# A change to a kernel

A Trainium2 kernel in raw Bass. Each change is traced through the code before it is run; then its result is given, and at the end why.

## The inputs

From the reference program:

~~~python
D_MODEL = 1024
BATCH = 1
SEQ = 256
DEPTH = 2
N_EVEN = (DEPTH + 1) // 2
N_ODD = DEPTH // 2
DN_ALPHA = (2.0 * DEPTH) ** 0.25
DN_BETA = (8.0 * DEPTH) ** -0.25
LN_EPS = 1e-5
NEG = -1e30
Q_BLOCK = 128
GM_WIDTH = D_MODEL // 2
GM_GROUPS = 4
GM_GROUP_DIM = GM_WIDTH // GM_GROUPS
GM_CHUNK = 128
MLA_HEADS = 8
MLA_NOPE = 64
MLA_ROPE = 32
MLA_V = 64
MLA_Q_RANK = D_MODEL // 4
MLA_KV_RANK = D_MODEL // 8
ROPE_BASE = 10000.0
AB_IN = 2 * GM_WIDTH + MLA_Q_RANK + MLA_KV_RANK + MLA_ROPE
AB_MIX = GM_WIDTH + MLA_HEADS * MLA_V
AB_SPLITS = (GM_WIDTH, 2 * GM_WIDTH, 2 * GM_WIDTH + MLA_Q_RANK,
             2 * GM_WIDTH + MLA_Q_RANK + MLA_KV_RANK)
NSA_HEADS = 16
NSA_GROUPS = 2
NSA_HPG = NSA_HEADS // NSA_GROUPS
NSA_DH = 64
NSA_CMP_LEN = 32
NSA_CMP_STRIDE = 16
NSA_CMP_HIDDEN = 256
NSA_SEL_LEN = 64
NSA_TOPK = 8
NSA_SEL_QBLOCK = 64
NSA_WINDOW = 512
NSA_BRANCHES = 3
NSA_KV = NSA_GROUPS * NSA_DH
C_MIX = NSA_HEADS * NSA_DH
NSA_FORCE = 1e4
MOE_GROUPS = 4
def setup_inputs(seed=0):
    out = dict(first_inputs(seed))
    for name, value in second_inputs(seed + 1).items():
        if name != "x":
            out[name + "_2"] = value
    return out
def setup_inputs(seed=0):
    import zlib
    import numpy as np
    out = dict(_drawn_inputs(seed))
    spreads = {}
    factors = {'ab_gm_ln_b': 7.038,
     'ab_mla_q_norm': 5.566,
     'ab_mla_kv_norm': 3.625,
     'c_cmp_pos': 3.972,
     'c_gate_b': 5.108,
     'moe_b_rg': 5.027,
     'moe_b_re': 5.488,
     'norm_mix_2': 7.652,
     'norm_ffn_2': 3.483,
     'attn_q_norm_2': 8.0,
     'attn_k_norm_2': 8.0,
     'moe_b_rg_2': 7.678,
     'moe_b_re_2': 6.547,
     'final_norm_2': 2.834}
    for name, (base, spread) in spreads.items():
        noise = np.random.default_rng([zlib.crc32(name.encode()), seed]).standard_normal(out[name].shape)
        drawn = base * np.exp(spread * noise) if base else spread * noise
        out[name] = __import__('jax').numpy.asarray(drawn.astype(out[name].dtype))
    for name, factor in factors.items():
        out[name] = (out[name] * factor).astype(out[name].dtype)
    return out
~~~

## The kernel

This version passes the check below. Parts that the changes do not touch are left out, as marked.

~~~python
from contextlib import ExitStack
import numpy as np
import concourse.bass as bass
from concourse import mybir
F32 = mybir.dt.float32
I32 = mybir.dt.int32
ALU = mybir.AluOpType
ACT = mybir.ActivationFunctionType
AX = mybir.AxisListType
P = 128
D = 1024
TOK = 256
TT = TOK // P
# ... lines 14 to 20 left out
NE = NG * EPG
CAP = 32
SIDE = P // CAP
ROUNDS = NE // SIDE
MAXPASS = TOK // CAP
START = 1
# ... lines 27 to 30 left out
FN1, FN2 = D // 4, D // 2
ALPHA = (2.0 * 2) ** 0.25
# ... lines 33 to 35 left out
    def __init__(self, kind, layer, fn=0):
        self.kind, self.layer, self.fn = kind, layer, fn
        self.slot0 = 0
        self.moe = 0
# ... lines 40 to 56 left out
def rows_before(moe, g):
    return sum(len(ns) for m in MOD_ROWS for h, ns in MOD_ROWS[m].items() if (m, h) < (moe, g))
class Place:
    def __init__(self, slot, use, after):
        self.slot, self.use, self.after = slot, use, after
def ring_places(plan):
    places = []
    last = {}
    uses = [0] * DEEP
    for ph in plan:
# ... lines 67 to 83 left out
def build_model(nc, a, out, plan):
    at = ring_places(plan)
    with ExitStack() as ctx:
        def sb(name, shape, dt=F32):
            return ctx.enter_context(nc.sbuf_tensor(name, shape, dt))
        def sem(name):
            return ctx.enter_context(nc.semaphore(name))
        ring = sb("ring", [P, RING, SLOT])
        X = sb("X", [P, TT, D])
        XT = sb("XT", [P, KC, TOK])
        HM = sb("HM", [P, TT, D])
        gain = sb("gain", [P, D])
        shift = sb("shift", [P, D])
        mod = sb("mod", [P, 6 * D])
        mod_rows = sb("mod_rows", [P, 512])
        select = sb("select", [P, 16])
        early_rows = sb("early", [P, D])
        raw = sb("raw", [P, 2 * KC])
        rope = sb("rope", [P, TT * 64])
        hgain = sb("hgain", [P, 2, 64])
        work = sb("work", [P, 11248])
        wr = sb("wr", [P, KC, 4 + NE])
# ... lines 106 to 112 stand in the diff
        iota_i = sb("iota_i", [P, CAP], I32)
        thresh = sb("thresh", [P, MAXPASS - 1])
        stat = sb("stat", [P, 64])
        half = sb("half", [P, 64])
        extra_f = sb("extra_f", [P, 4])
        extra_i = sb("extra_i", [1, 4, 2], I32)
        acc = ctx.enter_context(nc.psum_tensor("acc", [P, TT, D], F32))
        pa = ctx.enter_context(nc.psum_tensor("pa", [P, 2, 512], F32))
        pb = ctx.enter_context(nc.psum_tensor("pb", [P, 2, 512], F32))
        x_loaded = sem("x_loaded")
        select_loaded = sem("select_loaded")
        consts = sem("consts")
        full = [sem(f"slot{i}_full") for i in range(DEEP)]
        freed = sem("slot_freed")
        h_ready = sem("h_ready")
# ... lines 128 to 131 left out
        squared = sem("squared")
        x_ready = sem("x_ready")
        tile_squares = sem("tile_squares")
# ... lines 135 to 137 left out
        var_ready = sem("var_ready")
# ... lines 139 to 141 left out
        result_ready = sem("result_ready")
        out_done = sem("out_done")
        phase_done = sem("phase_done")
        S = {}
# ... lines 146 to 149 left out
        class Link:
            def __init__(self, eng, s):
                self.eng, self.s, self.n = eng, s, 0
            def __call__(self, ins):
                self.n += 1
                ins.then_inc(self.s, 1)
                self.eng.wait_ge(self.s, self.n)
# ... lines 157 to 159 left out
        def slot_wait(eng, q):
            eng.wait_ge(full[at[q].slot], FILL * at[q].use)
# ... lines 162 to 184 left out
        def source(ph):
            return X if ph.kind in ("ab", "nsa") or (ph.kind == "moe" and ph.fn == FN1) else HM
# ... lines 187 to 190 left out
        def input_wait(eng, ph, t=TT - 1):
            if ph.h == 0:
                eng.wait_ge(x_loaded, 16)
                eng.wait_ge(consts, CONSTS)
            else:
                eng.wait_ge(h_ready, TT * (ph.h - 1) + t + 1)
        def transpose_tensor(pe, src, ph=None):
# ... lines 198 to 204 left out
        def transpose_scalar(act, n, dst):
            act.wait_ge(xt_ps, 2 * n + 1)
            nc.scalar.copy(dst[:, :, 0:P], by_chunk(pa)).then_inc(xt_ready, 1)
# ... lines 208 to 210 left out
        def gain_pool(pool, n, g, b=None):
            if n:
                pool.wait_ge(ln_used, n)
            if b is None:
                pool.dma_start(gain[:, :], g.partition_broadcast(P)).then_inc(ln_loaded, 32)
                return
            pool.dma_start(gain[:, :], g.partition_broadcast(P)).then_inc(ln_loaded, 16)
            pool.dma_start(shift[:, :], b.partition_broadcast(P)).then_inc(ln_loaded, 16)
# ... lines 219 to 225 left out
        def pow_pool(pool, cols, eps=None, own=None):
            n = served.next()
            if own is None:
                pool.wait_ge(var_ready, varied.next())
            else:
                pool.wait_ge(tile_squares, own)
            x = stat[:, cols]
            if eps is not None:
                nc.gpsimd.tensor_scalar(x, x, eps, None, ALU.add).then_inc(eps_added, 1)
                pool.wait_ge(eps_added, n)
            else:
                pool.sem_inc(eps_added, 1)
            nc.gpsimd.tensor_tensor(x, x, half[:, 0:cols.stop - cols.start], ALU.pow).then_inc(rstd_ready, 1)
        def tile_pows(pool, eps):
            for t in range(TT):
# ... lines 241 to 266 stand in the diff
            nc.scalar.activation(to, x, ACT.Square, scale=float(D) ** -0.5, accum_out=stat[:, col:col + 1]).then_inc(squared, 1)
            act.wait_ge(squared, squares.next())
            act.sem_inc(ready, 1)
        def squares_scalar(act, first, to=junk):
# ... lines 271 to 276 stand in the diff
            dve.sem_inc(ln_used, 1)
        def scaled_vector(dve, ln, link, n):
            dve.wait_ge(row_copied, n)
# ... lines 280 to 288 stand in the diff
                to = by_partition(to, FN2)
                halves = [(x[:, h], s[:, h], m[:, h], to[:, h]) for h in range(FN2 // FN1)]
# ... lines 291 to 296 stand in the diff
            last.then_inc(h_ready, 1)
            dve.wait_ge(h_ready, h)
        def gated_vector(dve, link, which, t, n):
            link(nc.vector.tensor_tensor(HM[:, t, :], acc[:, t, :], mod_of(which)[:, :], ALU.mult))
            nc.vector.tensor_tensor(X[:, t, :], X[:, t, :], HM[:, t, :], ALU.add).then_inc(x_ready, 1)
            dve.wait_ge(x_ready, n)
        def mixed_vector(dve, ph, link):
            nxt = plan[ph.i + 1]
            dve.wait_ge(row_copied, ROWS_BY[ph.kind])
# ... lines 306 to 318 left out
        m_yg = XT[:, :, P:TOK]
# ... lines 320 to 326 left out
        lent = [area.take(SLOT), area.take(SLOT), mod[:, 0:SLOT]]
        R = [{n: sem(f"{n}{k}") for n in (
            "p_ready", "pw_ready", "rank_next", "gathered", "xg_copied", "pwt_ps", "pwt_copied", "silu_done", "hh_ready", "ht_ps", "ht_copied", "y_copied", "added")} for k in ("", "_x")]
        xfull = [sem(f"xslot{i}_full") for i in range(XSLOTS)]
# ... lines 331 to 336 stand in the diff
        def moe_names(ph):
            if ph.fn == FN1:
                return a["moe_w_gate"][ph.layer], a["moe_w_up"][ph.layer], a["moe_w_down"][ph.layer]
            return a["moe_w1_2"][ph.layer], a["moe_w3_2"][ph.layer], a["moe_w2_2"][ph.layer]
        def router_pool(pool, ph):
            s = "" if ph.fn == FN1 else "_2"
            if ph.moe:
                pool.wait_ge(assign_ready, ph.moe)
            for lo, hi, n in ((0, NG, "g"), (NG, NG + NE, "e")):
                w = a[f"moe_w_r{n}{s}"][ph.layer]
                for h in range(2):
                    form = "(k p) n -> p k n" if ph.fn == FN1 else "(p k) n -> p k n"
                    pool.dma_start(wr[:, 4 * h:4 * h + 4, lo:hi], w[h * 512:(h + 1) * 512].rearrange(form, p=P)).then_inc(wr_loaded, 16)
                pool.dma_start(br[:, lo:hi], a[f"moe_b_r{n}{s}"][ph.layer].partition_broadcast(P)).then_inc(wr_loaded, 16)
        def next_router_pool(pool, ph):
            if ph.i + 1 < len(plan) and plan[ph.i + 1].kind == "moe":
                router_pool(pool, plan[ph.i + 1])
        def router_tensor(pe, ph):
            src = source(ph)
            for t in range(TT):
                if t:
                    warm_tensor(pe, pb[:, 0, :], 8)
                input_wait(pe, ph, t)
                for k in range(KC):
# ... lines 361 to 373 stand in the diff
            nc.tensor.matmul(pb[:, 0, NE:2 * NE], before[:, :], m_a[:, 1, :], start=True, stop=False)
            nc.tensor.matmul(pb[:, 0, NE:2 * NE], ones[:, :], m_a[:, 0, :], start=False, stop=True)
            nc.tensor.matmul(pb[:, 1, 0:NE], ones[:, :], m_a[:, 0, :], start=True, stop=False)
            nc.tensor.matmul(pb[:, 1, 0:NE], ones[:, :], m_a[:, 1, :], start=False, stop=True).then_inc(ranks_done, 1)
# ... lines 378 to 387 stand in the diff
            nc.scalar.copy(by_partition(HM[:, t, :], FN1), X[:, t, :].rearrange("p (h f r) -> p h f r", h=1, f=P)).then_inc(by_run, 1)
        def router_scalar(act, ph):
# ... lines 390 to 394 left out
        def router_vector(dve, ph, link):
# ... lines 396 to 409 left out
            v.tensor_tensor(m_g[1], lg, bc(gmax.unsqueeze(2), [P, TT, NG]), ALU.subtract).then_inc(rexp_in, 1)
# ... lines 411 to 419 left out
            v.tensor_tensor(dif, l2, l1, ALU.subtract).then_inc(rexp_in, 1)
# ... lines 421 to 437 left out
        def overfull_vector(dve, ph, link):
# ... lines 439 to 444 left out
            dve.sem_inc(extra_ready, 1)
# ... lines 446 to 464 left out
        def round_sync(sp, ph, g, wait_free, fills, slot_of, inc):
            gate, up, down = moe_names(ph)
# ... lines 467 to 525 left out
        def round_tensor(pe, ph, r, t, wait_full, free, slot_of, whole=False, g=None):
# ... lines 527 to 532 left out
            pe.wait_ge(r["p_ready"], t + 1 + START)
            pe.wait_ge(r["y_copied"], 2 * t + START)
# ... lines 535 to 540 left out
            pe.wait_ge(r["pw_ready"], t + 1 + START)
            pe.wait_ge(r["hh_ready"], t + START)
# ... lines 543 to 545 left out
            pe.wait_ge(r["pwt_copied"], t + 1 + START)
            pe.wait_ge(r["ht_copied"], t + START)
            pe.wait_ge(r["xg_copied"], 2 * (t + 1) + START)
# ... lines 549 to 561 left out
            pe.wait_ge(r["hh_ready"], t + 1 + START)
# ... lines 563 to 566 left out
            pe.wait_ge(r["ht_copied"], t + 1 + START)
# ... lines 568 to 571 left out
            for c in range(0 if whole else n_down):
                wait_full(n_up + c)
                held = slot_of(n_up + c).rearrange("p (j f) -> p j f", j=SIDE)
                for h in range(2):
                    for j in range(SIDE):
                        last = nc.tensor.matmul(pa[j * CAP:(j + 1) * CAP, h, :], m_ht[:, c, j * CAP:(j + 1) * CAP],
                                                held[:, j, h * 512:(h + 1) * 512], start=(c == 0), stop=(c == n_down - 1))
                last.then_inc(*free)
            pe.wait_ge(r["y_copied"], 2 * (t + 1) + START)
            for tt in range(TT):
# ... lines 582 to 587 stand in the diff
            act.wait_ge(r["gathered"], t + 1 + START)
            nc.scalar.copy(m_xg[:, 0:4, :], pa[:, 0, :].rearrange("p (k c) -> p k c", c=P)).then_inc(r["xg_copied"], 1)
            if r is R[0]:
                rows_scalar(act, ph, g)
            freed_gate(act)
# ... lines 593 to 600 stand in the diff
            ex = bass.ds(g * SIDE, SIDE)
            shape = [P, TT, SIDE, CAP]
            dve.wait_ge(r["rank_next"], t + START)
            dve.wait_ge(r["gathered"], t + START)
# ... lines 605 to 608 left out
            dve.wait_ge(r["p_ready"], t + 1 + START)
            if r is R[0] and g == 0:
                weights_vector(dve, ph, link)
                overfull_vector(dve, ph, link)
            dve.wait_ge(r["pwt_ps"], t + START)
            v.tensor_tensor(gated, one, bc(m_w[:, :, ex].unsqueeze(3), shape), ALU.mult).then_inc(r["pw_ready"], 1)
            v.tensor_scalar(m_rank[:, :, ex], m_rank[:, :, ex], float(CAP), None, ALU.subtract).then_inc(r["rank_next"], 1)
            dve.wait_ge(r["gathered"], t + 1 + START)
            v.tensor_copy(m_xg[:, 4:8, :], pa[:, 1, :].rearrange("p (k c) -> p k c", c=P)).then_inc(r["xg_copied"], 1)
            dve.wait_ge(r["pwt_ps"], t + 1 + START)
            v.tensor_copy(m_pwt, pb[:, 1, 0:TOK]).then_inc(r["pwt_copied"], 1)
            if r is R[0]:
                rows_vector(dve, ph, link, g)
            dve.wait_ge(r["silu_done"], t + 1 + START)
            freed_up(dve)
# ... lines 624 to 631 stand in the diff
                whole_sync(sp, ph, g)
            sp.wait_ge(extra_ready, ph.moe + 1)
            more = sp.value_load(extra_i[0:1, ph.moe, 0:1], min_val=0, max_val=MAXPASS - 1)
            base = sp.value_load(extra_i[0:1, ph.moe, 1:2], min_val=0, max_val=4 * (MAXPASS - 1))
            unit = UNITS // n
            with sp.If(more > 0):
                sp.wait_ge(freed, ph.slot0 + ROUNDS * n)
                with sp.Fori(0, more) as ps:
                    with sp.Fori(0, ROUNDS) as g:
                        t = (base + ps) * ROUNDS + g
# ... lines 642 to 645 left out
            sp.wait_ge(xfreed, (base + more) * (ROUNDS * UNITS) + CREDIT)
        def moe_tensor(pe, ph):
            n = moe_slots(ph.fn)
            router_tensor(pe, ph)
            for g in range(ROUNDS):
                q = ph.slot0 + g * n
                round_tensor(pe, ph, R[0], g + ROUNDS * ph.moe, lambda i: slot_wait(pe, q + i), (freed, 1),
# ... lines 653 to 655 left out
            base = pe.value_load(extra_i[0:1, ph.moe, 1:2], min_val=0, max_val=4 * (MAXPASS - 1))
            unit = UNITS // n
            with pe.If(more > 0):
                pe.wait_ge(R[0]["y_copied"], 2 * ROUNDS * (ph.moe + 1) + START)
                with pe.Fori(0, more) as ps:
                    with pe.Fori(0, ROUNDS) as g:
                        t = (base + ps) * ROUNDS + g
                        def wait_full(i):
                            pe.wait_ge(xfull[i % XSLOTS], t * (FILL * UNITS // XSLOTS) + 32 * unit * (i // XSLOTS + 1))
                        round_tensor(pe, ph, R[1], t, wait_full, (xfreed, unit), lambda i: ring[:, i % XSLOTS, :])
        def moe_other(eng, ph, body, last=False):
            n = moe_slots(ph.fn)
            up = n - ph.fn // P
            for g in range(ROUNDS):
                body(R[0], g + ROUNDS * ph.moe, g,
# ... lines 671 to 678 stand in the diff
            unit = UNITS // n
            with eng.If(more > 0):
                eng.wait_ge(R[0]["added"], ROUNDS * (ph.moe + 1) + START)
                eng.wait_ge(R[0]["rank_next"], ROUNDS * (ph.moe + 1) + START)
                with eng.Fori(0, more) as ps:
                    with eng.Fori(0, ROUNDS) as g:
                        t = (base + ps) * ROUNDS + g
                        body(R[1], t, g,
                             lambda e: e.wait_ge(xfreed, t * UNITS + (CREDIT + unit * up)),
                             lambda e: e.wait_ge(xfreed, t * UNITS + (CREDIT + unit * up)),
                             lambda e: e.wait_ge(xfreed, t * UNITS + (CREDIT + UNITS)))
            if last:
                eng.wait_ge(R[1]["added"], (base + more) * ROUNDS + START)
# ... lines 692 to 698 stand in the diff
            g.affine_select(out=ident[:, :], in_=ident[:, :], compare_op=ALU.not_equal, fill=1.0, base=0,
                            pattern=[[-1, P]], channel_multiplier=1).then_inc(consts, 1)
            link(g.memset(before[:, :], 1.0))
            g.affine_select(out=before[:, :], in_=before[:, :], compare_op=ALU.is_gt, fill=0.0, base=0,
                            pattern=[[1, P]], channel_multiplier=-1).then_inc(consts, 1)
            link(g.memset(causal[:, :], 0.0))
            g.affine_select(out=causal[:, :], in_=causal[:, :], compare_op=ALU.is_ge, fill=NEG, base=0,
                            pattern=[[-1, P]], channel_multiplier=1).then_inc(consts, 1)
            link(g.iota(iota_i[:, :], pattern=[[1, CAP]], base=1, channel_multiplier=0))
            g.tensor_copy(iota[:, :], iota_i[:, :]).then_inc(consts, 1)
            link(g.tensor_copy(thresh[:, :], iota_i[:, 0:MAXPASS - 1]))
            link(g.tensor_scalar(thresh[:, :], thresh[:, :], float(CAP), None, ALU.mult))
            g.memset(extra_f[:, :], 0.0).then_inc(consts, 1)
# ... lines 712 to 719 left out
        part_copied, row_ps, row_copied = sem("part_copied"), sem("row_ps"), sem("row_copied")
# ... lines 721 to 763 left out
        def block_scalar(act, ph, layer, n, early):
# ... lines 765 to 767 left out
            nc.scalar.copy(d_part(n, early), d_bank).then_inc(part_copied, 1)
# ... lines 769 to 778 left out
        flat_xt = XT[:, 0:4, :].rearrange("p k c -> p (k c)")
        def rows_tensor(pe, ph, g):
# ... lines 781 to 786 left out
            for i, n in enumerate(blocks):
                nc.tensor.matmul(pa[:, i, :], bc(select[:, n:n + 1], [P, P]), mod_rows[:, :], start=True, stop=True).then_inc(row_ps, 1)
        def rows_done(pe, ph, g):
            if g in MOD_ROWS.get(ph.moe, {}):
                pe.wait_ge(row_copied, rows_before(ph.moe, g) + 2)
        def rows_scalar(act, ph, g):
# ... lines 793 to 799 left out
            for i, n in enumerate(blocks):
                act.wait_ge(row_ps, rows_before(ph.moe, g) + i + 1)
                dst = mod[:, n * 512:(n + 1) * 512] if n < MODC else c_mod[:, (n - MODC) * 512:(n - MODC + 1) * 512]
                nc.scalar.copy(dst, pa[:, i, :]).then_inc(row_copied, 1)
# ... lines 804 to 807 left out
            if (ph.moe, g) == (1, 3):
                act.wait_ge(cx_rstd, 2)
                for t in range(TT):
                    nc.scalar.mul(g_cx[:, t, :], g_cx[:, t, :], stat[:, 34 + t:35 + t]).then_inc(cx_normed, 1)
        def rows_vector(dve, ph, link, g):
            v = nc.vector
            if (ph.moe, g) == (1, 2):
                dve.wait_ge(small, ph.small)
                dve.wait_ge(row_copied, 4)
                link(v.scalar_tensor_tensor(c_mod[:, D:], c_mod[:, D:], 1.0, early_rows[:, :], ALU.add, ALU.mult))
            if (ph.moe, g) == (1, 4):
                dve.wait_ge(row_copied, 8)
                link(v.scalar_tensor_tensor(mod_of(1), mod_of(1), 1.0, early_rows[:, :], ALU.add, ALU.mult))
            if ph.moe == 1 and g in (4, 5):
# ... lines 822 to 825 left out
                if t == TT - 1:
                    dve.sem_inc(cx_ready, 1)
# ... lines 828 to 837 left out
        def context_done(pe, ph, g):
            if ph.moe == 1 and g >= ROUNDS - TT:
                pe.wait_ge(cx_copied, g - (ROUNDS - TT) + 1)
        def context_scalar(act, ph, g):
            if ph.moe == 1 and g >= ROUNDS - TT:
                t = g - (ROUNDS - TT)
                act.wait_ge(cx_ps, t + 1)
                nc.scalar.copy(g_hct[:, :, t * P:(t + 1) * P], by_chunk(pa)).then_inc(cx_copied, 1)
# ... lines 846 to 897 left out
        def att_scalar(act, ph, sp):
            n0, n = ph.att0, ph.natt
            for i in range(n + 3):
# ... lines 901 to 919 left out
                if j >= 0 and j % sp["per_pair"] == sp["per_pair"] - 1:
                    act.wait_ge(s_pv, n0 + j + 1)
                    to, heads = sp["out"](j // sp["per_pair"])
# ... lines 923 to 925 left out
        def att_vector(dve, ph, sp):
            n0, n = ph.att0, ph.natt
            v = nc.vector
            for i in range(n + 1):
# ... lines 930 to 944 left out
                if j >= 0:
# ... lines 946 to 949 left out
                    if sp["gate"]:
                        sums = sums.rearrange("p (t u) -> p t u", u=2)
                        v.tensor_tensor(sums, sums, sp["gate"](j), ALU.mult).then_inc(s_gated, 1)
# ... lines 953 to 959 left out
        def out_tensor(pe, ph, q0):
# ... lines 961 to 975 left out
            pe.sem_inc(mix_done, 1)
# ... lines 977 to 1016 left out
        TURN_AT = {5: 0, 6: 1}
# ... lines 1018 to 1031 left out
        def gqa_tensor(pe, ph):
            def w_of(k):
                return slot(ph.slot0 + k // 2)[:, 0:3072].rearrange("p (k c) -> p k c", k=2)[:, k % 2, :]
            pe.wait_ge(R[0]["y_copied"], 2 * ROUNDS * 2 + START)
# ... lines 1036 to 1074 left out
            def extra(pe, i):
# ... lines 1076 to 1079 left out
                if i in TURN_AT:
# ... lines 1081 to 1086 left out
                    for c in range(4):
                        last = nc.tensor.transpose(second_heads(h)[0][:, c, :], HM[:, 1, (4 * h + c) * P:(4 * h + c + 1) * P], ident[:, :])
                    last.then_inc(qt_ps, 1)
            att_tensor(pe, ph, gqa_spec(extra))
            out_tensor(pe, ph, ph.slot_mod + MODC)
        def gqa_scalar(act, ph):
# ... lines 1093 to 1099 stand in the diff
                nc.scalar.copy(g_v[:, 2 + t, :], pa[:, t, 256:512]).then_inc(cx_kv, 1)
            transpose_scalar(act, ph.xt, XT)
# ... lines 1102 to 1104 left out
            nc.scalar.copy(HM[:, 0, :], acc[:, 1, :]).then_inc(q_copied, 1)
            act.wait_ge(kt_ps, 1)
            nc.scalar.copy(g_kt[:, 0:2, :], pa[:, :, :]).then_inc(kt_copied, 1)
            nc.scalar.copy(g_kt[:, 2:4, :], pb[:, :, :]).then_inc(kt_copied, 1)
            act.wait_ge(freed, ph.slot0 + 4)
            nc.scalar.activation(g_sq[1], acc[:, 0, :], ACT.Square).then_inc(q_squared, 1)
            nc.scalar.copy(HM[:, 1, :], acc[:, 0, :]).then_inc(q_copied, 1)
            act.wait_ge(qt_ps, 1)
            nc.scalar.mul(g_q[:, 0:4, 0:P], acc[:, 1, 0:512].rearrange("p (k c) -> p k c", c=P), HD ** -0.5).then_inc(qt_copied, 1)
            def extra(act, i):
                if i in BLOCK_AT:
                    block_scalar(act, ph, 1, BLOCK_AT[i], None)
                if i in TURN_AT:
                    turned, to = second_heads(TURN_AT[i])
                    act.wait_ge(qt_ps, 2 + TURN_AT[i])
                    nc.scalar.mul(to, turned, HD ** -0.5).then_inc(qt_copied, 1)
            att_scalar(act, ph, gqa_spec(extra))
        def gqa_vector(dve, ph, link):
# ... lines 1123 to 1142 left out
            v.tensor_scalar(stat[:, 32:48], stat[:, 32:48], 1.0 / HD, RMS_EPS, ALU.mult, ALU.add).then_inc(var_ready, 1)
# ... lines 1144 to 1165 left out
            def spread(t):
# ... lines 1167 to 1169 left out
                v.tensor_scalar(cols, cols, 1.0 / HD, RMS_EPS, ALU.mult, ALU.add).then_inc(var_ready, 1)
# ... lines 1171 to 1179 left out
            dve.sem_inc(q_ready, 1)
# ... lines 1181 to 1183 left out
            def extra(dve, i):
# ... lines 1185 to 1188 left out
                elif i <= 3:
                    rotate(heads(1), 1, 0, (i - 1,))
                    if i == 3:
                        dve.sem_inc(q_ready, 1)
# ... lines 1193 to 1222 left out
        def fourier_tensor(pe, ph):
            input_wait(pe, ph)
            pe.wait_ge(f_loaded, 16)
            for c in range(KC):
                if c >= 4:
                    pe.wait_ge(f_copied[c % 2], c // 2 - 1)
                for t in range(TT):
                    last = nc.tensor.matmul((pa, pb)[c // 2 % 2][:, c % 2, :], HM[:, t, c * P:(c + 1) * P], f_tab[:, t, :, :],
# ... lines 1231 to 1238 left out
                        last = nc.tensor.matmul(acc[:, c // 4, (c % 4) * TOK:(c % 4 + 1) * TOK], f_tab[:, i, s, (c % 2) * P:(c % 2 + 1) * P],
                                                f_a[:, 2 * g + i, s * TOK:(s + 1) * TOK], start=(i + s == 0), stop=(i + s == 2))
# ... lines 1241 to 1247 stand in the diff
                nc.scalar.copy(f_a[:, c, 0:TOK], ps[:, 0:TOK])
                nc.scalar.mul(f_a[:, c, TOK:], ps[:, TOK:], -1.0).then_inc(f_copied[1], 1)
            act.wait_ge(f_done, 1)
            nc.scalar.copy(XT[:, 0:4, :], acc[:, 0, :].rearrange("p (k c) -> p k c", c=TOK)).then_inc(s_out, 1)
# ... lines 1252 to 1258 stand in the diff
                v.tensor_copy(f_a[:, c, 0:TOK], ps[:, 0:TOK])
                v.tensor_scalar(f_a[:, c, TOK:], ps[:, TOK:], -1.0, None, ALU.mult).then_inc(f_copied[0], 1)
# ... lines 1261 to 1331 left out
        def ab_pool(pool, ph):
            pool.wait_ge(consts, CONSTS)
# ... lines 1334 to 1402 left out
        def ab_scalar(act, ph):
# ... lines 1404 to 1411 left out
            act.dma_start(gain[:, 0:GW], a["ab_gm_ln_g"][0].partition_broadcast(P)).then_inc(b_small, 16)
            act.dma_start(gain[:, GW:D], a["ab_gm_ln_b"][0].partition_broadcast(P)).then_inc(b_small, 16)
# ... lines 1414 to 1420 left out
            nc.scalar.activation(b_u, pa[:, :, :].rearrange("p a (m c) -> p (a m) c", m=2), ACT.Gelu_apprx_tanh).then_inc(gelu_ready, 1)
            act.wait_ge(latt_ps, 1)
            nc.scalar.copy(b_latt, pb[:, :, :].rearrange("p a (m c) -> p (a m) c", m=2)[:, 0:3, :]).then_inc(latt_copied, 1)
# ... lines 1424 to 1433 left out
        def ab_vector(dve, ph, link):
# ... lines 1435 to 1478 left out
            mv = stat[:, 24:28].rearrange("p (t s) -> p t s", s=2)
# ... lines 1480 to 1522 left out
        SH, SG, SD = 16, 2, 64
        CL, CS = 32, 16
        NB = TOK // CS - CL // CS + 1
# ... lines 1526 to 1560 left out
        def nsa_spec(extra=None, extra_vector=None):
# ... lines 1562 to 1590 left out
            return dict(CAUSAL, scores=scores, values=values, more_blocks=more_blocks, width=lambda i: (6 + i % 2 * 2) * P, masked=True,
                        per_pair=2, extra=extra, extra_vector=extra_vector, out=lambda n: (XT[:, n, :], acc[:, 0, 0:TOK]),
                        pt=work[:, 9200:11248].rearrange("p (a c) -> p a c", a=2),
                        gate=lambda i: n_gate[:, :, (i % 2 + 1) * SH + i // 2 * 2:(i % 2 + 1) * SH + i // 2 * 2 + 2])
# ... lines 1595 to 1600 left out
        def nsa_pool(pool, ph):
# ... lines 1602 to 1614 left out
            for m, fill in ((n_open, 0.0), (n_shut, NEG)):
                nc.gpsimd.affine_select(out=m, in_=m, compare_op=ALU.is_ge, fill=fill, base=-(CL - 1),
                                        pattern=[[P, TT], [-CS, NB]], channel_multiplier=1).then_inc(n_opened, 1)
# ... lines 1618 to 1699 left out
        def nsa_scalar(act, ph):
# ... lines 1701 to 1708 left out
            def scaled(b):
# ... lines 1710 to 1734 left out
        def nsa_vector(dve, ph, link):
# ... lines 1736 to 1771 left out
            def block_max(g):
                e = n_e[:, :, heads(g), 0:NB]
                link(v.tensor_reduce(n_max[:, :, heads(g)], e, AX.X, ALU.max))
                v.tensor_tensor(e, e, bc(n_max[:, :, heads(g)].unsqueeze(3), [P, TT, GH, NB]), ALU.subtract).then_inc(n_xin, 1)
# ... lines 1776 to 1781 left out
            def block_weights(g):
# ... lines 1783 to 1785 left out
                dve.sem_inc(n_pr, 1)
# ... lines 1787 to 1802 left out
        last_ph = plan[-1]
        final = last_ph.kind not in ("ab", "nsa") and last_ph.fn != FN1
        @block.sync
        def _(sp):
            sp.dma_start(X[:, :, :], a["x"].rearrange("(t p) d -> p t d", p=P)).then_inc(x_loaded, 16)
# ... lines 1808 to 1811 left out
            for t in range(TT):
                if final:
                    sp.wait_ge(result_ready, t + 1)
                else:
                    sp.wait_ge(phase_done, len(plan))
                sp.dma_start(out[t * P:(t + 1) * P, :], X[:, t, :]).then_inc(out_done, 16)
# ... lines 1818 to 1840 left out
        def _(pe):
            pe.sem_inc(xfreed, CREDIT)
            for r in R:
                for s in r.values():
                    pe.sem_inc(s, START)
            for ph in plan:
                if ph.kind == "moe":
                    moe_tensor(pe, ph)
                elif ph.kind != "mod":
                    dict(ab=ab_tensor, nsa=nsa_tensor, gqa=gqa_tensor, fourier=fourier_tensor)[ph.kind](pe, ph)
        @block.scalar
        def _(act):
            for ph in plan:
                if ph.kind == "moe":
                    if ph.fn == FN2:
                        squares_scalar(act, ph.x0 - TT)
                    if ph.fn == FN1:
                        by_run_scalar(act, ph, 0)
                    transpose_scalar(act, ph.xt, XT)
# ... lines 1860 to 1870 stand in the diff
            dve.wait_ge(x_loaded, 16)
            dve.wait_ge(consts, CONSTS)
            dve.wait_ge(select_loaded, 16)
            for ph in plan:
                if ph.kind == "moe":
                    transpose_vector(dve, ph.xt, XT)
                    router_vector(dve, ph, link)
# ... lines 1878 to 1887 stand in the diff
                if ph.i + 1 < len(plan) and ph.fn == FN1 and plan[ph.i + 1].kind == "mod":
                    dve.sem_inc(x_ready, TT)
# ... lines 1890 to 1897 stand in the diff
    moe = xt = h = ln = small = att = out_ = masked = mix = x = 0
    for i, (kind, layer, fn) in enumerate(kinds):
        ph = Phase(kind, layer, fn)
        ph.i = i
        block1 = kind in ("ab", "nsa") or fn == FN1
        if not block1 and kind != "mod":
            h += 1
        ph.narrow = sum(q.fn == FN1 for q in plan)
        ph.slot0, ph.moe, ph.xt, ph.h, ph.ln, ph.att0, ph.out0, ph.masked0 = slot, moe, xt, h, ln, att, out_, masked
        ph.natt = {"ab": 4, "nsa": 16, "gqa": 16}.get(kind, 0)
        ph.slot_mod = slot + {"nsa": 6, "gqa": 4}.get(kind, 0)
        ph.nout = {"ab": 5, "nsa": 8, "gqa": 8, "fourier": 2}.get(kind, 0)
        small += 16 * {"ab": 0, "nsa": 9, "moe": 0, "gqa": 0, "fourier": 0, "mod": 0}[kind]
        ph.small = small
        slot += ph.slots()
        moe += kind == "moe"
        xt += {"mod": 0, "fourier": 0, "gqa": 1}.get(kind, 1)
# ... lines 1915 to 1917 left out
        ln += kind not in ("mod", "gqa")
        ph.lnh = h
        h += block1
        ph.mix = mix
        mix += kind in ("ab", "nsa", "gqa", "fourier")
# ... lines 1923 to 1929 stand in the diff
    n = 16
    inv = np.float32(10000.0) ** (-np.arange(n, dtype=np.float32) / np.float32(n))
# ... lines 1932 to 1973 left out
~~~

## The check

Each version is built for the chip and then run in the instruction-level simulator with its race detector on. The run must end, and the outputs must be finite and agree with the reference within bounds. A version can fail by a data race, a semaphore race, a deadlock, NaN or inf, wrong values, a read of memory that it has not written, or a refusal by the build. The simulator fills memory that was never written with NaN and refuses most reads of bytes that still belong to an earlier tile.

## Change 1, to the kernel above

~~~diff
--- before.py
+++ after.py
@@ -106,7 +106,7 @@
         br = sb("br", [P, 4 + NE])
         ident = sb("ident", [P, P])
         ones = sb("ones", [P, P])
-        zeros = sb("zeros", [P, P])
+        scaled = sb("scaled", [P, P])
         before = sb("before", [P, P])
         causal = sb("causal", [P, P])
         iota = sb("iota", [P, CAP])
@@ -241,26 +241,35 @@
                 pow_pool(pool, slice(32 + t, 33 + t), eps)
         def rstd_wait(dve):
             dve.wait_ge(rstd_ready, awaited.next())
+        def tile_wait(eng, ph, t):
+            if t == 0:
+                eng.wait_ge(first_added, ph.moe + 1)
+            else:
+                eng.wait_ge(R[0]["added"], ROUNDS * (ph.moe + 1) + START)
         def ln_vector(dve, ph, link, mixed=False):
             dve.wait_ge(ln_loaded, 32 * (ph.ln + 1))
             v = nc.vector
             for t in range(TT):
+                x = X[:, t, :]
+                total = x if mixed else acc[:, t, :]
+                st, mv = stat[:, 12 * t:12 * t + 12], stat[:, 24 + 2 * t:26 + 2 * t]
                 if mixed:
                     dve.wait_ge(mix_done, TT * ph.mix + t + 1)
-                x = X[:, t, :]
-                st, mv = stat[:, 12 * t:12 * t + 12], stat[:, 24 + 2 * t:26 + 2 * t]
-                link(v.scalar_tensor_tensor(x, x, ALPHA, acc[:, t, :], ALU.mult, ALU.add))
+                    link(v.scalar_tensor_tensor(x, x, ALPHA, acc[:, t, :], ALU.mult, ALU.add))
+                else:
+                    tile_wait(dve, ph, t)
                 for h in range(2):
-                    last = v.bn_stats(st[:, 6 * h:6 * h + 6], X[:, t, h * 512:(h + 1) * 512])
+                    last = v.bn_stats(st[:, 6 * h:6 * h + 6], total[:, h * 512:(h + 1) * 512])
                 link(last)
                 link(v.bn_aggr(mv, st))
                 v.tensor_scalar(stat[:, 32 + t:33 + t], mv[:, 1:2], LN_EPS, None, ALU.add).then_inc(var_ready, 1)
-                link(v.scalar_tensor_tensor(x, x, mv[:, 0:1], gain[:, :], ALU.subtract, ALU.mult))
+                link(v.scalar_tensor_tensor(x, total, mv[:, 0:1], gain[:, :], ALU.subtract, ALU.mult))
                 rstd_wait(dve)
                 v.scalar_tensor_tensor(x, x, stat[:, 32 + t:33 + t], shift[:, :], ALU.mult, ALU.add).then_inc(h_ready, 1)
                 dve.wait_ge(h_ready, TT * ph.lnh + t + 1)
             dve.sem_inc(ln_used, 1)
         junk = work[:, 0:D]
+        spare_bank = pb[:, :, :].rearrange("p a c -> p (a c)")
         def mod_of(i):
             return mod[:, i * D:(i + 1) * D]
         def square_scalar(act, x, col, to=junk, ready=var_ready):
@@ -271,6 +280,13 @@
             for t in range(TT):
                 act.wait_ge(x_ready, first + t + 1)
                 square_scalar(act, X[:, t, :], 32 + t, to)
+        def summed_squares_scalar(act, ph):
+            for t in range(TT):
+                tile_wait(act, ph, t)
+                square_scalar(act, acc[:, t, :], 32 + t, spare_bank, sum_squared)
+                act.sem_inc(var_ready, 1)
+        def sum_squared_wait(dve, ph, t):
+            dve.wait_ge(sum_squared, TT * (ph.moe - 2) + t + 1)
         def scale_vector(dve, ln, link, which):
             dve.wait_ge(ln_loaded, 32 * (ln + 1))
             link(nc.vector.scalar_tensor_tensor(shift[:, :], mod_of(which + 1), 1.0, gain[:, :], ALU.add, ALU.mult))
@@ -280,9 +296,11 @@
             dve.wait_ge(ln_loaded, 32 * (ln + 1))
             link(nc.vector.scalar_tensor_tensor(mod_of(1), mod_of(1), 1.0, gain[:, :], ALU.add, ALU.mult))
             dve.sem_inc(ln_used, 1)
-        def modulate_vector(dve, link, which, t, h):
+        def modulate_vector(dve, link, which, t, h, summed=None):
             v = nc.vector
-            x, s, m, to = X[:, t, :], shift[:, :] if which == 3 else mod_of(1), mod_of(which), HM[:, t, :]
+            if summed:
+                sum_squared_wait(dve, summed, t)
+            x, s, m, to = acc[:, t, :] if summed else X[:, t, :], shift[:, :] if which == 3 else mod_of(1), mod_of(which), HM[:, t, :]
             halves = [(x, s, m, to)]
             if which == 3:
                 x, s, m = (z.rearrange("p (h f r) -> p h f r", h=FN2 // FN1, f=P) for z in (x, s, m))
@@ -291,6 +309,8 @@
             for x, s, m, to in halves:
                 last = v.tensor_tensor(to, x, s, ALU.mult)
             link(last)
+            if summed:
+                v.tensor_copy(X[:, t, :], acc[:, t, :])
             rstd_wait(dve)
             for x, s, m, to in halves:
                 last = v.scalar_tensor_tensor(to, to, stat[:, 32 + t:33 + t], m, ALU.mult, ALU.add)
@@ -331,6 +351,7 @@
         xfreed = sem("xslot_freed")
         by_run = sem("source_by_run")
         logits_done, ranks_done = sem("logits_done"), sem("ranks_done")
+        first_added, sum_squared = sem("first_tile_added"), sem("sum_squared")
         assign_ready, extra_ready = sem("assign_ready"), sem("extra_ready")
         rexp_in, rexp_out = sem("router_exp_in"), sem("router_exp_out")
         wr_loaded = sem("router_loaded")
@@ -361,13 +382,13 @@
                     last = nc.tensor.transpose(by_chunk((pa, pb)[t])[:, k, :], src[:, t, k * P:(k + 1) * P], ident[:, :])
                 last.then_inc(xt_ps, 1)
                 if t == 0:
-                    clear_tensor(pe, ph, 0)
+                    carry_tensor(pe, ph, 0)
                     pe.wait_ge(wr_loaded, 96 * (ph.moe + 1))
                 pe.wait_ge(xt_ready, 2 * ph.xt + t + 1)
                 for k in range(KC):
                     last = nc.tensor.matmul(pa[:, 0, t * 64:t * 64 + NG + NE], XT[:, k, t * P:(t + 1) * P], wr[:, k, :], start=(k == 0), stop=(k == KC - 1))
             last.then_inc(logits_done, 1)
-            clear_tensor(pe, ph, 1)
+            carry_tensor(pe, ph, 1)
             warm_tensor(pe, pb[:, 0, :], 6)
             pe.wait_ge(assign_ready, ph.moe + 1)
             nc.tensor.matmul(pb[:, 0, 0:NE], before[:, :], m_a[:, 0, :], start=True, stop=True)
@@ -378,10 +399,10 @@
             warm_tensor(pe, pa[:, 0, :], 4)
         def warm_tensor(pe, bank, n):
             for i in range(n):
-                nc.tensor.matmul(bank[:, 0:P], zeros[:, :], ident[:, :], start=True, stop=True)
-        def clear_tensor(pe, ph, t):
+                nc.tensor.matmul(bank[:, 0:P], scaled[:, :], ident[:, :], start=True, stop=True)
+        def carry_tensor(pe, ph, t):
             for h in range(2):
-                nc.tensor.matmul(acc[:, t, h * 512:(h + 1) * 512], zeros[:, :], source(ph)[:, t, h * 512:(h + 1) * 512],
+                nc.tensor.matmul(acc[:, t, h * 512:(h + 1) * 512], (scaled if ph.fn == FN1 else ident)[:, :], X[:, t, h * 512:(h + 1) * 512],
                                  start=True, stop=True)
         def by_run_scalar(act, ph, t):
             input_wait(act, ph, t)
@@ -582,6 +603,8 @@
                 for h in range(2):
                     last = nc.tensor.matmul(acc[:, tt, h * 512:(h + 1) * 512], m_pwt[:, tt * P:(tt + 1) * P],
                                             m_yg[:, 4 * h:4 * h + 4, :], start=False, stop=True, skip_group_check=True)
+                if g == ROUNDS - 1 and tt == 0:
+                    last.then_inc(first_added, 1)
             last.then_inc(r["added"], 1)
         def round_scalar(act, ph, r, t, g, freed_gate, freed_all):
             fn = ph.fn
@@ -593,8 +616,9 @@
             nc.scalar.activation(m_silu[:, 0:fn], pb[:, 0, 0:fn], ACT.Silu).then_inc(r["silu_done"], 1)
             if r is R[0]:
                 context_scalar(act, ph, g)
-            freed_all(act)
-            nc.scalar.copy(m_yg[:, 0:4, :], pa[:, 0, :].rearrange("p (k c) -> p k c", c=P)).then_inc(r["y_copied"], 1)
+            if fn == FN1:
+                freed_all(act)
+                nc.scalar.copy(m_yg[:, 0:4, :], pa[:, 0, :].rearrange("p (k c) -> p k c", c=P)).then_inc(r["y_copied"], 1)
         def round_vector(dve, ph, link, r, t, g, freed_up, freed_all):
             fn = ph.fn
             v = nc.vector
@@ -624,8 +648,15 @@
             v.tensor_tensor(m_hh[:, 0:fn], m_silu[:, 0:fn], pb[:, 1, 0:fn], ALU.mult).then_inc(r["hh_ready"], 1)
             dve.wait_ge(r["ht_ps"], t + 1 + START)
             v.tensor_copy(m_ht[:, 0:fn // P, :], pb[:, 0, 0:fn].rearrange("p (c s) -> p c s", s=P)).then_inc(r["ht_copied"], 1)
+            if r is R[0] and g == 0 and ph.moe == 3:
+                dve.wait_ge(row_copied, rows_before(ph.moe, 1))
             freed_all(dve)
-            v.tensor_copy(m_yg[:, 4:8, :], pa[:, 1, :].rearrange("p (k c) -> p k c", c=P)).then_inc(r["y_copied"], 1)
+            if fn == FN1:
+                v.tensor_copy(m_yg[:, 4:8, :], pa[:, 1, :].rearrange("p (k c) -> p k c", c=P)).then_inc(r["y_copied"], 1)
+            else:
+                for h in range(2):
+                    v.tensor_tensor(m_yg[:, 4 * h:4 * h + 4, :], pa[:, h, :].rearrange("p (k c) -> p k c", c=P),
+                                    mod_of(5)[:, h * 512:(h + 1) * 512].rearrange("p (k c) -> p k c", c=P), ALU.mult).then_inc(r["y_copied"], 1)
         def moe_sync(sp, ph):
             n = moe_slots(ph.fn)
             for g in range(ROUNDS):
@@ -671,8 +702,6 @@
                      lambda e: e.wait_ge(freed, ph.slot0 + g * n + up - 2),
                      lambda e: e.wait_ge(freed, ph.slot0 + g * n + up),
                      lambda e: e.wait_ge(freed, ph.slot0 + g * n + n))
-            if last:
-                eng.wait_ge(R[0]["added"], ROUNDS * (ph.moe + 1) + START)
             eng.wait_ge(extra_ready, ph.moe + 1)
             more = eng.value_load(extra_i[0:1, ph.moe, 0:1], min_val=0, max_val=MAXPASS - 1)
             base = eng.value_load(extra_i[0:1, ph.moe, 1:2], min_val=0, max_val=4 * (MAXPASS - 1))
@@ -692,7 +721,9 @@
         def tables_pool(pool, link):
             g = nc.gpsimd
             g.memset(ones[:, :], 1.0).then_inc(consts, 1)
-            g.memset(zeros[:, :], 0.0).then_inc(consts, 1)
+            link(g.memset(scaled[:, :], 0.0))
+            g.affine_select(out=scaled[:, :], in_=scaled[:, :], compare_op=ALU.not_equal, fill=ALPHA, base=0,
+                            pattern=[[-1, P]], channel_multiplier=1).then_inc(consts, 1)
             g.memset(half[:, :], -0.5).then_inc(consts, 1)
             g.memset(mod_rows[:, :], 0.0).then_inc(consts, 1)
             link(g.memset(ident[:, :], 0.0))
@@ -1093,7 +1124,7 @@
             moe = plan[ph.i - 2]
             for t in range(TT):
                 act.wait_ge(h_ready, TT * moe.lnh + t + 1)
-                square_scalar(act, X[:, t, :], 32 + t, flat_xt, tile_squares)
+                square_scalar(act, X[:, t, :], 32 + t, spare_bank, tile_squares)
             act.wait_ge(kv_done, 1)
             for t in range(TT):
                 nc.scalar.copy(g_k[:, 2 + t, :, 0, :], pa[:, t, 0:256].rearrange("p (j e) -> p j e", j=NKV)).then_inc(cx_kv, 1)
@@ -1241,7 +1272,6 @@
             last.then_inc(f_done, 1)
             out_tensor(pe, ph, ph.slot0)
         def fourier_scalar(act, ph):
-            squares_scalar(act, ph.x0 - TT, flat_xt)
             for c in range(1, KC, 2):
                 act.wait_ge(f_ps, c + 1)
                 ps = (pa, pb)[c // 2 % 2][:, c % 2, :]
@@ -1252,7 +1282,7 @@
         def fourier_vector(dve, ph, link):
             v = nc.vector
             for t in range(TT):
-                modulate_vector(dve, link, 0, t, TT * (ph.h - 1) + t + 1)
+                modulate_vector(dve, link, 0, t, TT * (ph.h - 1) + t + 1, plan[ph.i - 2])
             for c in range(0, KC, 2):
                 dve.wait_ge(f_ps, c + 1)
                 ps = (pa, pb)[c // 2 % 2][:, c % 2, :]
@@ -1860,11 +1890,11 @@
                     if ph.fn == FN1:
                         by_run_scalar(act, ph, 1)
                     router_scalar(act, ph)
-                    moe_other(act, ph, lambda r, t, g, gate, up, every: round_scalar(act, ph, r, t, g, gate, every))
+                    moe_other(act, ph, lambda r, t, g, gate, up, every: round_scalar(act, ph, r, t, g, gate, every), last=ph.fn == FN2)
+                    if ph.fn == FN2:
+                        summed_squares_scalar(act, ph)
                 elif ph.kind != "mod":
                     dict(ab=ab_scalar, nsa=nsa_scalar, gqa=gqa_scalar, fourier=fourier_scalar)[ph.kind](act, ph)
-            if final:
-                squares_scalar(act, last_ph.x0)
         @block.vector
         def _(dve):
             link = Link(dve, vec)
@@ -1878,10 +1908,6 @@
                     moe_other(dve, ph, lambda r, t, g, gate, up, every: round_vector(dve, ph, link, r, t, g, up, every), last=True)
                     if ph.fn == FN1:
                         ln_vector(dve, ph, link)
-                    else:
-                        dve.wait_ge(row_copied, rows_before(ph.moe + (ph.moe == 3), 0))
-                        for t in range(TT):
-                            gated_vector(dve, link, 5, t, ph.x0 + t + 1)
                 elif ph.kind != "mod":
                     dict(ab=ab_vector, nsa=nsa_vector, gqa=gqa_vector, fourier=fourier_vector)[ph.kind](dve, ph, link)
                 dve.sem_inc(phase_done, 1)
@@ -1890,8 +1916,10 @@
             if final:
                 dve.wait_ge(ln_loaded, 32 * (last_ph.ln + 2))
                 for t in range(TT):
+                    sum_squared_wait(dve, last_ph, t)
+                    link(nc.vector.tensor_tensor(HM[:, t, :], acc[:, t, :], gain[:, :], ALU.mult))
                     rstd_wait(dve)
-                    nc.vector.scalar_tensor_tensor(X[:, t, :], X[:, t, :], stat[:, 32 + t:33 + t], gain[:, :], ALU.mult, ALU.mult).then_inc(result_ready, 1)
+                    nc.vector.tensor_scalar(X[:, t, :], HM[:, t, :], stat[:, 32 + t:33 + t], None, ALU.mult).then_inc(result_ready, 1)
 def make_plan(kinds):
     plan = []
     slot = 0
@@ -1923,7 +1951,7 @@
         if block1:
             x = TT
         ph.x0 = x
-        x += 0 if block1 or kind == "mod" else TT
+        x += TT if kind in ("gqa", "fourier") else 0
         plan.append(ph)
     return plan
 def axis_tables():
~~~

### Trace

1. The hunks in order.
   - `zeros` becomes `scaled` (SBUF, same size).
   - `tile_wait` is new, and `ln_vector` reads `acc` directly after a MoE.
   - `spare_bank` names both banks of `pb`. `summed_squares_scalar` and `sum_squared_wait` are added.
   - `modulate_vector` gains `summed`, reading `acc` and copying it to `X`.
   - Semaphores `first_added` and `sum_squared` are added.
   - `clear_tensor` becomes `carry_tensor`, and `warm_tensor` uses `scaled`.
   - `round_tensor` increments `first_added` in the last round.
   - For FN2, both `m_yg` halves move to VectorE and are gated by `mod_of(5)`.
   - `moe_other` loses the `R[0]["added"]` wait.
   - `tables_pool` builds `scaled`.
   - The gqa squares go to `spare_bank`. Fourier loses its squares and passes `plan[ph.i - 2]`.
   - The scalar and vector blocks and the final scaling change. The `x` counts change in `make_plan`.

2. Constants. `link(g.memset(scaled...))` completes before `affine_select(... fill=ALPHA ...).then_inc(consts, 1)`. One increment replaces one, so `CONSTS` still fits. The pattern is that of `ident`, so `scaled` is ALPHA on the diagonal. Is the name shadowed? `def scaled(b)` lies inside `nsa_scalar` and is local there. Warm matmuls now write finite nonzero values, but the printed later matmuls into those banks begin with `start=True`.

3. Carry. FN1 gives acc = ALPHA·X and FN2 gives acc = X, with `start=True` on each of the banks (t, h). Later matmuls use `start=False`, so they add, as the Trainium skill's PSUM page states for set bits. Is X final at that moment? Tile 0's carry follows `input_wait(pe, ph, 0)` and tile 1's follows `input_wait(pe, ph, 1)`. For FN2, `h_ready` comes from `modulate_vector`, which follows the update of X. For FN1 it comes from `ln_vector`'s last write of X. Both are ordered.

4. `first_added`. In the last round, tt=0 writes banks 0 and 1 of `acc` and its last matmul increments; tt=1 then takes banks 2 and 3 and increments `added`. Matmuls complete in program order on this engine. The count is one per MoE, and `ph.moe + 1` matches for 1, 2, 3, 4. The `g=` argument of the R[0] call is in left-out lines, though `rows_tensor(pe, ph, g)` needs it as well. R[1] has g=None and does not increment. With extra passes, can tile 0 be read too early? `eng.wait_ge(R[1]["added"], (base + more) * ROUNDS + START)` precedes the tile waits, and ScalarE now gets `last=ph.fn == FN2`. That closes it.

5. FN1 normalisation. `bn_stats` reads 512 columns of PSUM, and the scalar_tensor_tensor has one PSUM input, `total`, with `gain` in SBUF. That obeys the one-PSUM-tensor limit. The last read of acc precedes the `h_ready` increment for that tile.

6. Squares of the sum. ScalarE reads acc[:, t], banks 2t and 2t+1, and writes `pb`. Is PE still using `pb`? The last round's gate, up and transposes precede the acc matmuls, and their readers are behind `hh_ready`, `ht_copied` and `pwt_copied`. Next, `fourier_tensor` starts with `input_wait`, whose `h_ready` needs rstd, and so both squares. Do VectorE and ScalarE read one acc bank together, which the skill's PSUM page calls a collision? `sum_squared` rises only after `act.wait_ge(squared, ...)`, and VectorE waits on it before its first read. While VectorE reads tile 0, ScalarE reads tile 1, in other banks.

7. Counts. MoE 2 raises `sum_squared` to 1, 2 and MoE 3 to 3, 4. The waits are TT*(moe-2)+t+1. For fourier, `plan[ph.i - 2]` carries moe=2 whether that entry is the MoE or the gqa phase before it, giving 1, 2; the final gives 3, 4. `var_ready` gets the same two increments at the same place in ScalarE's order, so the Pool pows match.

8. `modulate_vector`, summed. HM = acc·mod_of(1) is linked, then X is copied without its own increment. The next VectorE instruction increments `h_ready` and VectorE waits for it. That engine is FIFO and the increment is on a later instruction, so X is written before the mix reads it. Does PE overwrite acc first? Its fourier work is behind `h_ready`.

9. Gated `m_yg`. Element (4h+k, c) is column h*512+k*128+c, the same slice of `mod_of(5)`. The input is one PSUM tensor and one SBUF tensor. `y_copied` still gains 2 per round, so thresholds 2(t+1)+START hold. Is the old `m_yg` still being read? `freed_all` waits for this round's down matmuls, which follow the previous round's acc matmuls in PE order.

10. `mod_of(5)`. At MoE 2, the removed wait needed only `rows_before(2, 0)`, rows written in MoE 1. ScalarE made those copies before its gqa copies, which the later VectorE work follows. At MoE 3 the new wait is `rows_before(3, 1)`, covering round 0. ScalarE's `rows_scalar` precedes its silu in that round, so the wait cannot deadlock. Whether blocks 10 and 11 sit in round 0 is in the left-out `MOD_ROWS`. `lent` takes `mod[:, 0:SLOT]`; `SLOT` is not printed, but a down slot viewed as four blocks of 1024 columns suggests 4096, below 5120.

11. `x_ready`. gqa has x0=2, then x=4; MoE 2 waits 2+1, 2+2. Fourier has x0=4, then 6; MoE 3 waits 5, 6. The removed `gated_vector` increments are matched by `x += TT if kind in ("gqa", "fourier")`.

12. gqa squares into `pb`. Tile t's square precedes rstd and so gqa's `h_ready` for t. The transposes into `pb` for tile 1 wait for that. The `kt` banks come after ScalarE's `cx_kv` copies, which are later on its queue. Context K/V uses `pa`. A warm-up matmul into `pb` in lines 1036 to 1074 would collide, but none is printed.

13. The removed `added` wait. With more=0, VectorE can raise `phase_done` for MoE 2 while PE still reads `m_pwt` and `m_yg`. Does a loader wait on that count and overwrite `work`? The printed uses of `phase_done` show no such loader; the `f_tab` load is left out. Fourier's own compute writes follow `sum_squared`. For HM, PE's gathers precede `first_added`.

14. Final. HM = acc·gain is linked, then multiplied by rstd into X, then `result_ready`. PE's last read of X is long past and `gain` is waited for.

15. Weighing. No printed line breaks an order, a count or an operand rule. The riskiest new access is ScalarE's write of `pb` beside PE; `input_wait` behind rstd closes it in fourier. What remains rests on left-out lines: `MOD_ROWS`, the gqa head, and users of `phase_done`. The forecast is a pass.

Verdict before the run: it passes the check (chance of passing: 70 in 100).

### Result

The version passed the check.

## Why change 1 passed

A near version failed with a data race:

~~~text
RaceCondition: Single-core race (core 0)
WRITE(XT) without proper synchronization with prior op READ(XT) which is PE instruction #2649, but this WRITE is only synchronized with PE instructions through #2648.
Prior Instruction I-4919 :  PE Matmult out=[dt.float32@acc_set+1024:[[2048, 128], [1, 512]]] in=[dt.float32@XT_set+128:[[2048, 128], [256, 4], [1, 128]], dt.float32@work_set+640:[[11248, 128], [1, 128]]] start_tensor_calc=False stop_tensor_calc=True tile_size=(128, 128) tile_position=(0, 0) 
[cut]
~~~

From that version to this one:

~~~diff
--- before.py
+++ after.py
@@ -270,4 +270,5 @@
             dve.sem_inc(ln_used, 1)
         junk = work[:, 0:D]
+        spare_bank = pb[:, :, :].rearrange("p a c -> p (a c)")
         def mod_of(i):
             return mod[:, i * D:(i + 1) * D]
@@ -283,5 +284,5 @@
             for t in range(TT):
                 tile_wait(act, ph, t)
-                square_scalar(act, acc[:, t, :], 32 + t, flat_xt, sum_squared)
+                square_scalar(act, acc[:, t, :], 32 + t, spare_bank, sum_squared)
                 act.sem_inc(var_ready, 1)
         def sum_squared_wait(dve, ph, t):
@@ -1124,5 +1125,5 @@
             for t in range(TT):
                 act.wait_ge(h_ready, TT * moe.lnh + t + 1)
-                square_scalar(act, X[:, t, :], 32 + t, flat_xt, tile_squares)
+                square_scalar(act, X[:, t, :], 32 + t, spare_bank, tile_squares)
             act.wait_ge(kv_done, 1)
             for t in range(TT):
~~~

After the change a single tile's sum is released early: `last.then_inc(first_added, 1)` fires after the tt=0 matmuls, while the tt=1 matmuls still read `m_yg`, which is `XT[:, :, P:TOK]`. The throwaway squares of tile 0 must therefore not land in those bytes of XT unless they first wait for the tt=1 matmuls. `spare_bank = pb[:, :, :]...` keeps that right: the round's gate, up and transpose work in `pb` is already finished and read.

The near version wrote them to `flat_xt`, `XT[:, 0:4, :]`. The message's prior read fits the first half of tile 1: output `acc_set+1024`, moving input XT offset 128 with four steps of 256, and a 128-column slice of `work` as weights, as `m_pwt` would be. The writer was ordered only through PE #2648, likely the increment of `first_added`; #2649 is the next matmul.

The cut message does not name the writer. Likely it is the gqa square of tile 0, which runs earlier and is reached through `ln_vector`'s `tile_wait` and `h_ready`. `summed_squares_scalar` has the same hole. Before the change, `eng.wait_ge(R[0]["added"], ...)` in VectorE's `moe_other` stood ahead of both `h_ready` and `x_ready`, so both squares followed every accumulation.

The deciding rule, that a write must be ordered after the prior read, comes from the message; the early release comes from the code.

On a chip. No chip run of this version is shown, and a pass in the simulator leaves that open.

The trace in hindsight. Step 6 decided it: it tested whether PE still used `pb` when the squares are written, and closed that with `hh_ready`, `ht_copied` and `pwt_copied`. Step 12 looked at PE's later writes of `pb` for gqa, but its words on the transposes and the K banks rest on the left-out gqa head. Neither step mentioned that tile 1's matmuls still read XT, the hazard which the choice of bank avoids.



Steps 4, 10 and 13 also leaned on left-out lines: the `g=` argument, `MOD_ROWS` and the `f_tab` load. The pass settles those doubts for the simulated inputs; a run with extra passes is not shown.

To carry over. When a wait for a whole accumulation is split into per-tile signals, list the operands that the remaining tiles still read, and check that early consumers' scratch outputs avoid those bytes as well as the banks still being written.
